# Gram matrices of the GLA intra-chunk attention levels computed as diagonal half-chunk blocks

A Trainium2 kernel in raw Bass, reviewed for correctness before it was run.

## The reference

~~~python
import math, functools
import jax, jax.numpy as jnp
from jax import lax
import numpy as np
D_MODEL = 2048
BATCH = 1
SEQ = 512
DEPTH = 1
DEC_BATCH = 8
DEC_SEQ = 4
PAST_LEN = 4096
PAGE_SIZE = 128
N_META = 16
NORM_EPS = 1e-6
A_WIDTH = D_MODEL
A_HEAD = 64
A_HEADS = A_WIDTH // A_HEAD
DECAY_LORA = max(32, int(round(1.8 * D_MODEL ** 0.5 / 32)) * 32)
AAA_LORA = max(32, int(round(1.8 * D_MODEL ** 0.5 / 32)) * 32)
LNX_EPS = 64e-5
B_HEADS = 4
B_KDIM = D_MODEL // 2
B_VDIM = D_MODEL
B_HK = B_KDIM // B_HEADS
B_HV = B_VDIM // B_HEADS
GATE_LORA = 16
GATE_TAU = 16.0
CHUNK = 64
SHIFT_COLS = 3 * A_WIDTH + DECAY_LORA + AAA_LORA
SHIFT_SPLITS = (A_WIDTH, 2 * A_WIDTH, 3 * A_WIDTH, 3 * A_WIDTH + DECAY_LORA)
REST_SIZES = (A_WIDTH, B_KDIM, B_KDIM, B_VDIM, GATE_LORA, B_VDIM, D_MODEL, D_MODEL)
REST_SPLITS = tuple(int(i) for i in np.cumsum(REST_SIZES)[:-1])
N_COLS = SHIFT_COLS + sum(REST_SIZES)
kernel_name = "hybrid_rwkv7_gla_gated_decoder_step"
def _rms_norm(x, g):
    xf = x.astype(jnp.float32)
    y = xf * lax.rsqrt(jnp.mean(xf * xf, axis=-1, keepdims=True) + NORM_EPS)
    return (y * g.astype(jnp.float32)).astype(x.dtype)
def _rwkv7_branch(zs, za, state, buf, mu, w0, w2, a0, a2, k_k, k_a, r_k, lnx_w, lnx_b):
    n, t, _ = zs.shape
    f32 = jnp.float32
    zf = zs.astype(f32)
    prev = jnp.concatenate([buf[:, None, :].astype(f32), zf[:, :-1]], axis=1)
    xs = zf + (prev - zf) * mu.astype(f32)
    r, k, v, w_lo, a_lo = jnp.split(xs, SHIFT_SPLITS, axis=-1)
    w = -jax.nn.softplus(-(w0 + jnp.tanh(w_lo) @ w2)) - 0.5
    decay = jnp.exp(-jnp.exp(w))
    a = jax.nn.sigmoid(a0 + a_lo @ a2)
    hd = lambda u: u.reshape(n, t, A_HEADS, A_HEAD)
    kk = hd(k * k_k)
    kk = kk / jnp.maximum(jnp.sqrt(jnp.sum(kk * kk, axis=-1, keepdims=True)), 1e-12)
    k = k * (1.0 + (a - 1.0) * k_a)
    r, k, v, decay, a = hd(r), hd(k), hd(v), hd(decay), hd(a)
    a_vec = -kk
    b_vec = kk * a
    def step(S, inp):
        r_t, w_t, k_t, v_t, a_t, b_t = inp
        sa = jnp.einsum('nhvk,nhk->nhv', S, a_t)
        S = S * w_t[:, :, None, :] + sa[..., None] * b_t[:, :, None, :] + v_t[..., None] * k_t[:, :, None, :]
        return S, jnp.einsum('nhvk,nhk->nhv', S, r_t)
    seq = tuple(jnp.swapaxes(u, 0, 1) for u in (r, decay, k, v, a_vec, b_vec))
    s_fin, y = lax.scan(step, state.astype(f32), seq)
    y = jnp.swapaxes(y, 0, 1)
    mean = jnp.mean(y, axis=-1, keepdims=True)
    var = jnp.mean(jnp.square(y - mean), axis=-1, keepdims=True)
    y = ((y - mean) * lax.rsqrt(var + LNX_EPS)).reshape(n, t, A_WIDTH) * lnx_w + lnx_b
    bonus = jnp.sum(r * k * r_k.astype(f32), axis=-1, keepdims=True) * v
    y = (y + bonus.reshape(n, t, A_WIDTH)) * jax.nn.silu(za.astype(f32))
    return y.astype(zs.dtype), s_fin, zs[:, -1]
def _gla_branch(q, k, v, g_lo, zb, state, gk_w2, gk_b, norm_w, front):
    n, t, _ = q.shape
    f32 = jnp.float32
    g = jax.nn.log_sigmoid(g_lo.astype(f32) @ gk_w2 + gk_b) / GATE_TAU
    q = q.astype(f32) * (B_HK ** -0.5)
    total = front + t
    c = min(CHUNK, total)
    n_chunks = -(-total // c)
    back = n_chunks * c - total
    def prep(u, d):
        u = jnp.pad(u.astype(f32), ((0, 0), (front, back), (0, 0)))
        return u.reshape(n, n_chunks, c, B_HEADS, d).transpose(1, 0, 3, 2, 4)
    mask = jnp.tril(jnp.ones((c, c), dtype=bool))[:, :, None]
    def step(S, inp):
        qc, kc, vc, gc = inp
        b = jnp.cumsum(gc, axis=2)
        o = jnp.einsum('nhtk,nhkv->nhtv', qc * jnp.exp(b), S)
        diff = b[:, :, :, None, :] - b[:, :, None, :, :]
        dec = jnp.exp(jnp.where(mask, diff, -jnp.inf))
        att = jnp.einsum('nhtk,nhsk,nhtsk->nhts', qc, kc, dec)
        o = o + jnp.einsum('nhts,nhsv->nhtv', att, vc)
        b_last = b[:, :, -1:, :]
        S = S * jnp.exp(b_last)[:, :, 0, :, None] + jnp.einsum('nhsk,nhsv->nhkv', kc * jnp.exp(b_last - b), vc)
        return S, o
    s_fin, o = lax.scan(step, state.astype(f32), (prep(q, B_HK), prep(k, B_HK), prep(v, B_HV), prep(g, B_HK)))
    o = o.transpose(1, 0, 3, 2, 4).reshape(n, n_chunks * c, B_HEADS, B_HV)[:, front:front + t]
    o = o * lax.rsqrt(jnp.mean(o * o, axis=-1, keepdims=True) + NORM_EPS) * norm_w.astype(f32)
    o = o.reshape(n, t, B_VDIM) * jax.nn.silu(zb.astype(f32))
    return o.astype(zb.dtype), s_fin
def _trunk(x, st_rwkv, st_shift, st_gla, gla_front, params):
    (norm_pre, w_in, rwkv_mu, rwkv_w0, rwkv_w2, rwkv_a0, rwkv_a2, rwkv_k_k, rwkv_k_a, rwkv_r_k,
     rwkv_lnx_w, rwkv_lnx_b, gla_gk_w2, gla_gk_b, gla_norm_w, w_out, norm_post) = params
    new_r, new_s, new_g = [], [], []
    for l in range(DEPTH):
        h = _rms_norm(x, norm_pre[l])
        z = h @ w_in[l]
        zs = z[..., :SHIFT_COLS]
        za, qb, kb, vb, glo, zb, ga, gb = jnp.split(z[..., SHIFT_COLS:], REST_SPLITS, axis=-1)
        oa, sr, ss = _rwkv7_branch(zs, za, st_rwkv[l], st_shift[l], rwkv_mu[l], rwkv_w0[l], rwkv_w2[l],
                                   rwkv_a0[l], rwkv_a2[l], rwkv_k_k[l], rwkv_k_a[l], rwkv_r_k[l],
                                   rwkv_lnx_w[l], rwkv_lnx_b[l])
        ob, sg = _gla_branch(qb, kb, vb, glo, zb, st_gla[l], gla_gk_w2[l], gla_gk_b[l], gla_norm_w[l], gla_front)
        m = jax.nn.sigmoid(ga) * oa + jax.nn.sigmoid(gb) * ob
        x = x + _rms_norm(m @ w_out[l], norm_post[l])
        new_r.append(sr.astype(x.dtype))
        new_s.append(ss.astype(x.dtype))
        new_g.append(sg.astype(x.dtype))
    return x, jnp.stack(new_r), jnp.stack(new_s), jnp.stack(new_g)
def setup_inputs(seed: int = 0) -> dict:
    key = jax.random.key(seed)
    ks = jax.random.split(key, 24)
    nrm = lambda k, s, sc: jax.random.normal(k, s, jnp.float32) * sc
    D = D_MODEL
    return {
        "x_prompt": nrm(ks[0], (BATCH, SEQ, D), 1.0),
        "x_sample": nrm(ks[1], (DEC_BATCH, DEC_SEQ, D), 1.0),
        "state_rwkv": nrm(ks[2], (DEPTH, DEC_BATCH, A_HEADS, A_HEAD, A_HEAD), 0.5),
        "state_shift": nrm(ks[3], (DEPTH, DEC_BATCH, SHIFT_COLS), 1.0),
        "state_gla": nrm(ks[4], (DEPTH, DEC_BATCH, B_HEADS, B_HK, B_HV), 1.0),
        "meta_tokens": nrm(ks[5], (N_META, D), 1.0),
        "norm_pre": 1.0 + nrm(ks[6], (DEPTH, D), 0.05),
        "w_in": nrm(ks[7], (DEPTH, D, N_COLS), D ** -0.5),
        "rwkv_mu": jax.random.uniform(ks[8], (DEPTH, SHIFT_COLS), jnp.float32, 0.0, 1.0),
        "rwkv_w0": jax.random.uniform(ks[9], (DEPTH, A_WIDTH), jnp.float32, -6.0, 0.0),
        "rwkv_w2": nrm(ks[10], (DEPTH, DECAY_LORA, A_WIDTH), DECAY_LORA ** -0.5),
        "rwkv_a0": nrm(ks[11], (DEPTH, A_WIDTH), 0.1),
        "rwkv_a2": nrm(ks[12], (DEPTH, AAA_LORA, A_WIDTH), AAA_LORA ** -0.5),
        "rwkv_k_k": 0.85 + nrm(ks[13], (DEPTH, A_WIDTH), 0.05),
        "rwkv_k_a": 1.0 + nrm(ks[14], (DEPTH, A_WIDTH), 0.05),
        "rwkv_r_k": nrm(ks[15], (DEPTH, A_HEADS, A_HEAD), 0.1),
        "rwkv_lnx_w": 1.0 + nrm(ks[16], (DEPTH, A_WIDTH), 0.05),
        "rwkv_lnx_b": nrm(ks[17], (DEPTH, A_WIDTH), 0.01),
        "gla_gk_w2": nrm(ks[18], (DEPTH, GATE_LORA, B_KDIM), GATE_LORA ** -0.5),
        "gla_gk_b": nrm(ks[19], (DEPTH, B_KDIM), 0.1),
        "gla_norm_w": 1.0 + nrm(ks[20], (DEPTH, B_HV), 0.05),
        "w_out": nrm(ks[21], (DEPTH, D, D), D ** -0.5),
        "norm_post": 1.0 + nrm(ks[22], (DEPTH, D), 0.05),
    }
def reference(x_prompt, x_sample, state_rwkv, state_shift, state_gla, meta_tokens, norm_pre, w_in, rwkv_mu,
              rwkv_w0, rwkv_w2, rwkv_a0, rwkv_a2, rwkv_k_k, rwkv_k_a, rwkv_r_k, rwkv_lnx_w, rwkv_lnx_b,
              gla_gk_w2, gla_gk_b, gla_norm_w, w_out, norm_post):
    params = (norm_pre, w_in, rwkv_mu, rwkv_w0, rwkv_w2, rwkv_a0, rwkv_a2, rwkv_k_k, rwkv_k_a, rwkv_r_k,
              rwkv_lnx_w, rwkv_lnx_b, gla_gk_w2, gla_gk_b, gla_norm_w, w_out, norm_post)
    dt = x_prompt.dtype
    meta = jnp.broadcast_to(meta_tokens.astype(dt)[None], (x_prompt.shape[0], N_META, D_MODEL))
    xp = jnp.concatenate([meta, x_prompt], axis=1)
    bp = x_prompt.shape[0]
    z_rwkv = jnp.zeros((DEPTH, bp, A_HEADS, A_HEAD, A_HEAD), dt)
    z_shift = jnp.zeros((DEPTH, bp, SHIFT_COLS), dt)
    z_gla = jnp.zeros((DEPTH, bp, B_HEADS, B_HK, B_HV), dt)
    hp, p_rwkv, p_shift, p_gla = _trunk(xp, z_rwkv, z_shift, z_gla, CHUNK - N_META, params)
    y_prompt = hp[:, N_META:]
    y_sample, s_rwkv, s_shift, s_gla = _trunk(x_sample, state_rwkv, state_shift, state_gla, 0, params)
    return (y_prompt, y_sample, p_rwkv, p_shift, p_gla, s_rwkv, s_shift, s_gla)
_drawn_inputs = setup_inputs
def setup_inputs(seed=0):
    import zlib
    import numpy as np
    out = dict(_drawn_inputs(seed))
    spreads = {}
    factors = {'rwkv_lnx_b': 8.0}
    for name, (base, spread) in spreads.items():
        noise = np.random.default_rng([zlib.crc32(name.encode()), seed]).standard_normal(out[name].shape)
        drawn = base * np.exp(spread * noise) if base else spread * noise
        out[name] = __import__('jax').numpy.asarray(drawn.astype(out[name].dtype))
    for name, factor in factors.items():
        out[name] = (out[name] * factor).astype(out[name].dtype)
    return out
~~~

## The kernel before

This version passed the check below.

Parts that the change does not touch are left out, as marked.

~~~python
from contextlib import ExitStack
from itertools import chain
import numpy as np
import concourse.bass as bass
from concourse import mybir
F32 = mybir.dt.float32
F32R = mybir.dt.float32r
I32 = mybir.dt.int32
ACT = mybir.ActivationFunctionType
ALU = mybir.AluOpType
MUL, ADD, SUB, MIN, MAX = ALU.mult, ALU.add, ALU.subtract, ALU.min, ALU.max
ds = bass.ds
P = 128
D = 2048
KT = D // P
META, SEQ, NSEQ, TS = 16, 512, 8, 4
TP = META + SEQ
T = TP + NSEQ * TS
TOK = T - META
HALF = T // 2
C = 64
NC = 9
NF = 8
TAIL = TP - NF * C
NPAIRS = NSEQ // 2
LAST = T - NF * C
GC = 128
GF = 4
GN = GF + 1
HEAD, LORA, GLORA = 64, 96, 16
SHIFT = 3 * D + 2 * LORA
NPAIR = D // P
BH, BK_, BV = 4, 256, 512
COL_ZA = SHIFT
COL_Q = COL_ZA + D
COL_K = COL_Q + D // 2
COL_V = COL_K + D // 2
COL_GLO = COL_V + D
COL_ZB = COL_GLO + GLORA
COL_GA = COL_ZB + D
COL_GB = COL_GA + D
ZW = 1 + TP + NSEQ * (TS + 1)
DV, DS, DG = 59, 11, 5
DED = 2
DCV, DCS, DCG = 66, 24, 3
DECAY = -0.5 * float(np.exp(-0.5))
class Signal:
    def __init__(self, ctx, nc, name, per=0):
        self.sem, self.name, self.per = ctx.enter_context(nc.semaphore(name)), name, per
# ... lines 50 to 60 left out
def build(nc, x_prompt, x_sample, state_rwkv, state_shift, state_gla, meta_tokens, norm_pre, w_in, rwkv_mu, rwkv_w0,
# ... lines 62 to 64 left out
    with ctx:
        def sb(name, shape, dt=F32):
            return ctx.enter_context(nc.sbuf_tensor(name, shape, dt))
        def sig(name, per=0):
            return Signal(ctx, nc, name, per)
        psum = ctx.enter_context(nc.psum_tensor("psum", [P, 8, 512], F32))
# ... lines 71 to 87 left out
        ARENA = (212863 - 71680 - 8192 - 32768 - 1024 - 768 - 192 - 1600 - 1800 - 4480 - 2240 - 16 - 512) // 4
        arena = sb("arena", [P, ARENA])
        ob_dram = nc.dram_tensor("ob_dram", [NPAIR, P, T], F32, kind="Internal").ap()
        m_dram = nc.dram_tensor("m_dram", [NPAIR, P, T], F32, kind="Internal").ap()
# ... lines 92 to 105 left out
        GK_B, NORM_W, MU_LO = 160, 168, 172
# ... lines 107 to 111 left out
        class Projection:
# ... lines 113 to 123 left out
            def split_hi(self, eng, i, mine, t, width=P, landed=None):
                for half in range(2):
                    eng.wait_ge(self.loaded[half].sem, self.loaded[half].at(i, landed or 16 * (t + 1)))
                    eng.wait_ge(self.half.sem, self.half.at(i, 2 * (t - 1)))
                    ks = slice(half * KT // 2, (half + 1) * KT // 2)
# ... lines 129 to 131 left out
            def split_lo(self, eng, i, mine, t, width=P, halves=(0, 1)):
                for half in halves:
# ... lines 134 to 138 left out
                    eng.wait_ge(self.lo.sem, self.lo.next(i))
            def steps(self, pe, i, t, width=P, first=0, tokens=HALF, base=0):
                for half in range(2):
                    cols = slice(first + half * tokens, first + (half + 1) * tokens)
                    for k in range(KT):
                        if k == 0:
# ... lines 145 to 153 left out
                        yield
            def two_halves(self, pe, t, banks, first, tokens, whole):
                pe.wait_ge(self.lo.sem, self.lo.at(0, 2 * t + 2))
                if t > 1:
                    pe.wait_ge(self.evacuated.sem, self.evacuated.at(0, 2 * t - 2))
                    pe.sem_inc(waited.sem, 1)
                for n in range(2 * KT):
                    half, k = (n // KT, n % KT) if whole else (n % 2, n // 2)
                    cols = slice(first + half * tokens, first + (half + 1) * tokens)
                    hi, lo = w_hi[t % 2][:, k, :], w_lo[t % 2][:, k, :]
                    out = bank[banks[half]][:, 0:tokens]
# ... lines 165 to 203 left out
        def token_shift(eng, i, mine, z, out, mu, n=P, done=None, scratch=None):
# ... lines 205 to 211 left out
            eng.wait_ge(mine.sem, mine.next(i))
            signal = done or mine
            eng.scalar_tensor_tensor(out=seqs(out)[0:n], in0=seqs(scratch)[0:n], scalar=mu, in1=z5[0:n, :, 1:],
                                          op0=MUL, op1=ADD).then_inc(signal.sem, 1)
# ... lines 216 to 229 left out
        q_s = exp_
        att = ar(GN, GC)
        kd_rows = ar(GN, BK_)
        span_start = ar(T)
# ... lines 234 to 241 left out
        gstate = [ar(2, BV) for _ in range(2)]
        sstate = [ar(2, BV) for _ in range(3)] + [gstate[(GF - 1) % 2]]
        q_tail = [ar(LAST) for _ in range(2)]
        ends = ar(2, GN + NSEQ)
        level_mask = ar(7, GC)
        member_c = ar(NPAIRS)
        ones = ar(P)
# ... lines 249 to 255 left out
        LEVELS = (1, 2, 4, 8, 16, 32, 64, 128)
        MAIN = NF * C
        LAST_HEAD = BH - 1
        SEQ_BANKS = ((4, 5), (7, 3))
# ... lines 260 to 268 left out
        TILES = (D, 0, 2 * D, COL_ZA, COL_GA, COL_GB)
# ... lines 270 to 300 left out
        def span_ends(x):
            return ((x[:, 0:GF * GC].rearrange("p (c t) -> p c t", c=GF), slice(0, GF)),
                    (x[:, GF * GC:TP].unsqueeze(1), slice(GF, GN)), (seqs(x), slice(GN, GN + NSEQ)))
        def restart():
            for s in own_signals:
                if s is not masks and s is not v_first and s is not s_first:
                    s.count = 0
        with nc.Block() as block:
            @block.sync
            def _(sp):
# ... lines 311 to 334 left out
                def load(i, t):
                    n = t % 12
                    first, step, n = ((COL_K, BK_, n), (COL_Q, BK_, n - 2), (COL_V, BV, n - 4), (COL_ZB, BV, n - 8))[
                        0 if n < 2 else 1 if n < 4 else 2 if n < 8 else 3]
                    pc.load(sp, i, t, lambda h: w_in[0, h * D // 2:(h + 1) * D // 2, ds(i * step + (first + t // 12 * step + n * P), P)])
                for t in range(5):
                    load(0, t)
# ... lines 342 to 351 left out
            def _(pool):
# ... lines 353 to 410 left out
                for n, level in enumerate(LEVELS):
                    if n:
# ... lines 413 to 415 left out
                        for sign, base in ((1, 0), (-1, level // 2 - 1)):
                            pool.affine_select(out=m, in_=m, compare_op=ALU.is_ge, fill=0.0, base=base,
                                               pattern=[[-sign * level, GC // level], [0, level // 2]], channel_multiplier=sign).then_inc(mine.sem, 1)
                            pool.wait_ge(mine.sem, mine.next(i))
                pool.memset(member_c, 1.0).then_inc(mine.sem, 1)
# ... lines 421 to 446 left out
                pool.wait_ge(mine.sem, mine.next(i))
                pool.memset(v_rows[:, GF, :], 0.0).then_inc(mine.sem, 1)
                pool.wait_ge(mine.sem, mine.next(i))
                pool.tensor_copy(span_start, chunk_start[:, :]).then_inc(mine.sem, 1)
                pool.wait_ge(mine.sem, mine.next(i))
                pool.memset(span_start[:, 0:GF * GC].rearrange("p (c t) -> p c t", c=GF)[:, :, C:C + 1], 1.0).then_inc(mine.sem, 1)
                pool.wait_ge(mine.sem, mine.next(i))
                pool.memset(att, 0.0).then_inc(mine.sem, 1)
# ... lines 455 to 468 left out
                def head_of(i, last=False):
# ... lines 470 to 494 left out
                    load_state(3)
                    pool.dma_start(p_gla[0, 0, ds(i, 1)].rearrange("h (n k) v -> k (h n) v", n=2), gstate[GF % 2]).then_inc(store_p.sem, 16)
                    for s in range(NSEQ):
                        pool.wait_ge(s8_next.sem, s8_next.at(i, s + 1))
# ... lines 499 to 521 left out
            def _(act):
# ... lines 523 to 612 left out
                def head_of(i, last=False):
# ... lines 614 to 634 left out
                    def kd_to_sbuf(n):
                        act.wait_ge(kd_turned.sem, kd_turned.at(i, n + 1))
                        for b in range(2):
                            chunks, w = (slice(GF, GN), LAST) if b else (slice(0, GF), GC)
                            signal = kd_rows_ready if b else mine
                            copy(kd_rows[0:w, chunks, n * P:(n + 1) * P],
                                 bank[4 + b][0:w, 0:(chunks.stop - chunks.start) * P].rearrange("p (c k) -> p c k", k=P)).then_inc(signal.sem, 1)
                            act.wait_ge(signal.sem, signal.next(i))
                    def o_to_sbuf(c):
                        act.wait_ge(o_done.sem, o_done.at(i, c + 1))
                        copy(o_all[:, :, c * GC:(c + 1) * GC], bank[2 + c % 2].rearrange("p (n t) -> p n t", n=4)).then_inc(o_read.sem, 1)
                        act.wait_ge(o_read.sem, o_read.next(i))
                    def more(t):
# ... lines 648 to 752 left out
            def _(dve):
# ... lines 754 to 831 left out
                def head_of(i, last=False):
                    restart()
                    mine = v_order
                    def take(level):
# ... lines 836 to 839 left out
                        signal = mine if w else level_taken
                        dve.copy_predicated(att[:, 0:GF, :], bc(m, GF).bitcast(I32), bank[2].rearrange("p (c t) -> p c t", c=GF)).then_inc(signal.sem, 1)
                        dve.wait_ge(signal.sem, signal.next(i))
                        if w:
                            dve.sem_inc(waited.sem, 1)
                            dve.copy_predicated(att[0:w, GF, 0:w], m[0:w, 0:w].bitcast(I32), bank[3][0:w, 0:w]).then_inc(level_taken.sem, 1)
                            dve.wait_ge(level_taken.sem, level_taken.next(i))
                    def diff(level):
                        L = LEVELS[level]
# ... lines 849 to 853 left out
                    def factors(level):
                        L = LEVELS[level]
# ... lines 856 to 861 left out
                    def rows(n):
                        dve.wait_ge(v_turned.sem, v_turned.at(i, n + 1))
                        for b in range(2):
                            chunks, w = (slice(GF, GN), LAST) if b else (slice(0, GF), GC)
                            signal = v_rows_ready if b else mine
                            dve.tensor_copy(v_rows[0:w, chunks, n * P:(n + 1) * P],
# ... lines 868 to 1013 left out
                            gate_scan(i, mine, 1, n)
                    dve.wait_ge(tail_root.sem, tail_root.at(i, 1))
                    dve.reciprocal(rs_tail, rs_tail).then_inc(mine.sem, 1)
                    dve.wait_ge(mine.sem, mine.next(i))
                    tt(gz_tail, gz_tail, bc(rs_tail, 4), MUL).then_inc(mine.sem, 1)
                    dve.wait_ge(mine.sem, mine.next(i))
                    tt(gz_tail, gz_tail, params[:, NORM_W:NORM_W + 4].unsqueeze(2).to_broadcast([P, 4, LAST]), MUL).then_inc(mine.sem, 1)
                    dve.wait_ge(mine.sem, mine.next(i))
                    tt(o_all[:, :, MAIN:T], o_all[:, :, MAIN:T], gz_tail, MUL).then_inc(merged.sem, 1)
                    dve.wait_ge(merged.sem, merged.next(i))
                    if not last:
                        mine.close()
                for i in range(BH):
                    head_of(i, last=i == LAST_HEAD)
            @block.tensor
            def _(pe):
                pe.sem_inc(pb.evacuated.sem, 2)
                pe.sem_inc(pc.evacuated.sem, 2)
                mm, tr = pe.matmul, pe.transpose
                pe.wait_ge(a_ones.sem, 1)
                def turn_tokens(t):
                    n = rows_of[t]
                    pe.wait_ge(a_xs.sem, t + 1)
                    for g in range(4):
                        if t:
                            pe.wait_ge(a_lo.sem, 4 * (t - 1) + g + 1)
                        for k in range(4):
                            m = tr(bank[4 + g][:, k * P:k * P + n], x_in[t][0:n, (4 * g + k) * P:(4 * g + k + 1) * P], ident[0:n, 0:n])
                        m.then_inc(a_tr.sem, 1)
                def turn_parameters():
                    pe.wait_ge(load_c.sem, load_c.total)
                    for n, (b, at, w) in enumerate(((2, 0, P), (2, P, 64), (3, 0, P), (3, P, P), (3, 2 * P, P))):
                        m = tr(bank[b][:, at:at + w], prow[0:w, n, :], ident[0:w, 0:w])
                    m.then_inc(a_par.sem, 1)
                turn_tokens(0)
                turn_tokens(1)
                turn_tokens(2)
                turn_parameters()
                turn_tokens(3)
                pe.wait_ge(a_lo.sem, 12)
                fill = pb.steps(pe, 0, 0, widths[0])
                for _ in range(KT):
                    next(fill)
                turn_tokens(4)
                pe.wait_ge(a_lo.sem, 20)
                for _ in fill:
                    pass
                pe.wait_ge(a_parc.sem, 2)
                for _ in pb.steps(pe, 0, 1, widths[1], base=2):
                    pass
                pe.wait_ge(pb.evacuated.sem, pb.evacuated.at(0, 2))
                def gate_logits(i, head, n):
                    if n == 0:
                        pe.wait_ge(load_gk.sem, load_gk.at(i, 16 * head + 16))
                        pe.sem_inc(waited.sem, 1)
                        if head:
                            pe.wait_ge(s8_next.sem, s8_next.at(i, NSEQ))
                            pe.sem_inc(waited.sem, 1)
                    for half in range(2):
                        m = mm(bank[6 - 2 * n + half][:, 0:HALF], gk_w[LORA:LORA + GLORA, n * P:(n + 1) * P], gate_low[:, half * HALF:(half + 1) * HALF],
                               start=True, stop=True)
                    m.then_inc(gk_done.sem, 1)
                fill = pc.steps(pe, 0, 0)
                for _ in range(KT):
                    next(fill)
                gate_logits(0, 0, 0)
                gate_logits(0, 0, 1)
                for _ in fill:
                    pass
                for t in range(1, 4):
                    pc.whole(pe, 0, t)
                pe.wait_ge(masks.sem, masks.count)
                def rwkv_tiles():
                    steps = chain(*(pd.steps(pe, 0, t) for t in range(3)))
                    for half in range(2):
                        pe.wait_ge(pc.evacuated.sem, pc.evacuated.at(LAST_HEAD, 23 + half))
                        pe.sem_inc(pd.evacuated.sem, 1)
                        for _ in range(KT):
                            next(steps)
                            yield
                    yield from steps
                def head_of(i, last=False):
                    fill = chain(*(pc.steps(pe, i, t) for t in range(4, 12 if last else 16)), rwkv_tiles() if last else ())
                    def run(n):
                        for _ in range(n):
                            next(fill, None)
                    def gram_level(level):
                        L = LEVELS[level]
                        if level == 0:
                            pe.wait_ge(pc.evacuated.sem, pc.evacuated.at(i, 8))
                            pe.sem_inc(waited.sem, 1)
                            pe.wait_ge(tail_root.sem, tail_root.at(i, 0))
                            pe.sem_inc(waited.sem, 1)
                        else:
                            pe.wait_ge(level_taken.sem, level_taken.at(i, level))
                            pe.sem_inc(waited.sem, 1)
                            pe.wait_ge(level_ready.sem, level_ready.at(i, level))
                            pe.sem_inc(waited.sem, 1)
                        for c in range(GN):
                            w = GC if c < GF else LAST if L <= TS else TAIL if L <= TAIL else 0
                            at = slice(c * GC, c * GC + w)
                            for n in range(2):
                                if w:
                                    left, right = (qk[n], qk[n]) if level else (k_g[n], q_g[n])
                                    m = mm(bank[2 + c // GF][0:w, c % GF * GC:c % GF * GC + w], left[:, at], right[:, at], start=(n == 0), stop=(n == 1))
                        m.then_inc(level_done.sem, 1)
                    def turn_rows(x, signal):
                        for c in range(GN):
                            w = GC if c < GF else LAST
                            m = tr(bank[4 + c // 4][0:w, c % 4 * P:(c % 4 + 1) * P], x[:, c * GC:c * GC + w], ident[:, :])
                        m.then_inc(signal.sem, 1)
                    def turn_v(n):
                        pe.wait_ge(pc.evacuated.sem, pc.evacuated.at(i, 2 * (4 + n) + 2))
                        pe.sem_inc(waited.sem, 1)
                        if n:
                            pe.wait_ge(v_rows_ready.sem, v_rows_ready.at(i, n))
                            pe.sem_inc(waited.sem, 1)
                        turn_rows(v_b[n % 2], v_turned)
                    run(10)
                    for level in range(8):
                        gram_level(level)
                        if level in (2, 4, 5, 7):
                            turn_v((2, 4, 5, 7).index(level))
                        run(20)
                    pe.wait_ge(v_rows_ready.sem, v_rows_ready.at(i, 4))
                    pe.sem_inc(waited.sem, 1)
                    pe.wait_ge(kd_ready.sem, kd_ready.at(i, 1))
                    pe.sem_inc(waited.sem, 1)
                    turn_rows(qk[0], kd_turned)
                    run(6)
                    pe.wait_ge(kd_ready.sem, kd_ready.at(i, 2))
                    pe.sem_inc(waited.sem, 1)
                    pe.wait_ge(kd_rows_ready.sem, kd_rows_ready.at(i, 1))
                    pe.sem_inc(waited.sem, 1)
                    turn_rows(qk[1], kd_turned)
                    run(6)
                    pe.wait_ge(kd_rows_ready.sem, kd_rows_ready.at(i, 2))
                    pe.sem_inc(waited.sem, 1)
                    pe.wait_ge(level_taken.sem, level_taken.at(i, 8))
                    pe.sem_inc(waited.sem, 1)
                    pe.wait_ge(q_s_ready.sem, q_s_ready.at(i, 2))
                    pe.sem_inc(waited.sem, 1)
                    kv = lambda n: slice(n * P, (n + 1) * P)
                    for c in range(GN):
                        w = GC if c < GF else TAIL
                        if c >= 2:
                            pe.wait_ge(s_ready.sem, s_ready.at(i, c - 1))
                            pe.sem_inc(waited.sem, 1)
                        for n in range(2):
                            m = mm(bank[4 + 2 * (c % 2) + n], kd_rows[0:w, c, kv(n)], v_rows[0:w, c, :], start=True, stop=True)
                        m.then_inc(ds_done.sem, 1)
                        if c:
                            pe.wait_ge(s_ready.sem, s_ready.at(i, c))
                            pe.sem_inc(waited.sem, 1)
                        if c == GF:
                            break
                        if c >= 2:
                            pe.wait_ge(o_read.sem, o_read.at(i, c - 1))
                            pe.sem_inc(waited.sem, 1)
                        for n in range(4):
                            out = bank[2 + c % 2][:, n * GC:(n + 1) * GC]
                            if c:
                                for k in range(2):
                                    mm(out, gstate[(c - 1) % 2][:, k, kv(n)], q_s[k][:, c * GC:(c + 1) * GC], start=(k == 0), stop=False)
                            m = mm(out, v_rows[:, c, kv(n)], att[:, c, :], start=(c == 0), stop=True)
                        m.then_inc(o_done.sem, 1)
                        run(18)
                    run(4)
                    pe.wait_ge(s_ready.sem, s_ready.at(i, GF))
                    pe.sem_inc(waited.sem, 1)
                    mm(bank[6], pick, v_rows[0:LAST, GF, :], start=True, stop=True)
                    for n in range(4):
                        m = mm(bank[7][32 * n:32 * n + 32, 0:P], pick[:, 32 * n:32 * n + 32], kd_rows[0:LAST, GF, kv(n % 2)], start=True, stop=True)
                    m.then_inc(rows8_done.sem, 1)
                    run(6)
                    pe.wait_ge(o_read.sem, o_read.at(i, GF - 1))
                    pe.sem_inc(waited.sem, 1)
                    pe.wait_ge(tails_ready.sem, tails_ready.at(i, 1))
                    pe.sem_inc(waited.sem, 1)
                    o8 = [bank[2][:, n * LAST:(n + 1) * LAST] for n in range(4)]
                    for n in range(4):
                        for k in range(2):
                            m = mm(o8[n], gstate[(GF - 1) % 2][:, k, kv(n)], q_tail[k], start=(n == 0 and k == 0), stop=False, skip_group_check=True)
                    m.then_inc(o8_begun.sem, 1)
                    pe.wait_ge(v_8_ready.sem, v_8_ready.at(i, 1))
                    pe.sem_inc(waited.sem, 1)
                    for p in range(NPAIRS):
                        for s in (2 * p, 2 * p + 1):
                            pe.wait_ge(load_s8[s % 4].sem, load_s8[s % 4].at(i, 16 * (s // 4 + 1)))
                            pe.sem_inc(waited.sem, 1)
                        for odd in range(2):
                            for n in range(2):
                                at, s = 32 * (2 * odd + n), 2 * p + odd
                                m = mm(bank[6][at:at + 32], q_pad[:, n, s, :], sstate[s % 4][:, n, :], start=(p == 0), stop=(p == NPAIRS - 1))
                        if p == NPAIRS - 1:
                            m.then_inc(o_rows_done.sem, 1)
                        pe.wait_ge(kd_pair_ready.sem, kd_pair_ready.at(i, p + 1))
                        pe.sem_inc(waited.sem, 1)
                        if p:
                            pe.wait_ge(s8_next.sem, s8_next.at(i, 2 * p))
                            pe.sem_inc(waited.sem, 1)
                        else:
                            pe.wait_ge(s_ready.sem, s_ready.at(i, GN))
                            pe.sem_inc(waited.sem, 1)
                            pe.wait_ge(o_read.sem, o_read.at(i, GF))
                            pe.sem_inc(waited.sem, 1)
                        if p == 1:
                            pe.wait_ge(root.sem, root.at(i, 1))
                            pe.sem_inc(waited.sem, 1)
                        for odd in range(2):
                            for n in range(2):
                                rows = slice(32 * (2 * odd + n), 32 * (2 * odd + n) + 32)
                                m = mm(bank[SEQ_BANKS[odd][n]], kd_pair[p % 2][rows], v_8[rows], start=True, stop=True)
                        m.then_inc(ds8_done.sem, 1)
                        run(10)
                        if p == 0:
# ... lines 1230 to 1232 left out
                            pe.sem_inc(waited.sem, 1)
                            mm(bank[3], ones, qk[0][:, 0:MAIN], start=True, stop=True).then_inc(sq_summed.sem, 1)
                        run(8)
                    pe.wait_ge(o_rows_ready.sem, o_rows_ready.at(i, 1))
                    pe.sem_inc(waited.sem, 1)
                    for n in range(4):
                        mm(o8[n][:, TAIL:LAST], o_rows8[:, kv(n)], place, start=False, stop=False, skip_group_check=True)
                    for n in range(4):
                        m = mm(o8[n], v_rows[:, GF, kv(n)], att[:, GF, 0:LAST], start=False, stop=True, skip_group_check=True)
                    m.then_inc(o_done.sem, 1)
                    if not last:
# ... lines 1244 to 1343 left out
        M_EARLY = 4
# ... lines 1345 to 1369 left out
        LAST_TURN = NPAIR - 1
        CROSSED = 4
        CHUNK_ORDER = (4, 0, 5, 1, 6, 2, 7, 3, 8)
# ... lines 1373 to 1375 left out
        MERGE_AT = 4
# ... lines 1377 to 1383 left out
        with nc.Block() as block:
# ... lines 1385 to 1395 left out
            def _(pool):
                def seed(eng, i, mine, t):
                    seeded.count = t if t < 6 else t - 3
                    first = (16, 0, 32)[t % 6] + t // 6
                    pool.tensor_copy(shift_buffers(z_[t % 2])[:, :, 0],
                                     shift_in[:, 0:384].rearrange("p (s j) -> p s j", j=48)[:, :, ds(i + first, 1)].rearrange(
                                         "p s j -> p (s j)")).then_inc(seeded.sem, 1)
                    eng.wait_ge(seeded.sem, seeded.next(i))
# ... lines 1404 to 1684 left out
            def _(dve):
# ... lines 1686 to 1692 left out
                def turn_of(i, last=False):
# ... lines 1694 to 1752 left out
                    for g in range(3):
                        dve.wait_ge(gram_done.sem, gram_done.at(i, g + 1))
                        cs, first, n = ((slice(0, 4), 2, 4), (slice(4, 8), 6, 4), (slice(NF, NC), 2, 1))[g]
                        for h in range(2):
                            signal = gram_read if h else mine
                            tt(gram[:, cs, h, :], bank[first + h][:, 0:n * P].rearrange("p (c t) -> p c t", c=n), bc(causal[:, g // 2, :], n), MUL).then_inc(signal.sem, 1)
                            dve.wait_ge(signal.sem, signal.next(i))
                    dve.wait_ge(decays_ready.sem, decays_ready.at(i, 1))
# ... lines 1761 to 1892 left out
            def _(pe):
                def turn_of(i, last=False):
# ... lines 1895 to 1900 left out
                    for n in range(2):
                        for half in range(2):
                            m = mm(bank[2 + 2 * n + half][:, 0:HALF], lora_w[n][0:LORA, :], lora[n][:, half * HALF:(half + 1) * HALF],
                                   start=True, stop=True)
                        m.then_inc(low_done.sem, 1)
                    def head_sums(x, b, signal):
                        for half in range(2):
                            m = mm(bank[b + half][:, 0:HALF], head_ones[:, :], x[:, half * HALF:(half + 1) * HALF], start=True, stop=True)
                        m.then_inc(signal.sem, 1)
                    fill = chain(*(pd.steps(pe, i, t) for t in (2, 3)[i == 0:]))
# ... lines 1911 to 1938 left out
                    def grams(g, cs, banks):
                        for c in cs:
                            for h in range(2):
                                at = (c % 4) * P
                                m = mm(bank[banks[h]][:, at:at + P], b_k[head[h], c, :], a_r[head[h], c, :], start=True, stop=True)
                        m.then_inc(gram_done.sem, 1)
                    def turn_v(cs, out):
# ... lines 1946 to 1948 left out
                    def half_of(c, h, crossed):
                        return head[1 - h if crossed and c < CROSSED else h]
                    def each(b, left, right, signal=None, crossed=(1, 1), keep=False):
                        for c in CHUNK_ORDER:
                            for identity in ((False, True) if keep and c < CROSSED else (False,)):
                                for h in range(2):
                                    out = pair(b, c, 1)[half_of(c, h, crossed[1])]
                                    at = half_of(c, h, crossed[0])
                                    m = mm(out, eye2[at] if identity else left(c)[at], right(c)[at], start=not identity,
                                           stop=identity or not keep or c >= CROSSED)
                        if signal:
                            m.then_inc(signal.sem, 1)
# ... lines 1961 to 1977 left out
                    for s in range(NSEQ):
                        for h in range(2):
                            m = mm(bank[5][head[h], 5 * C:6 * C], a8g[head[h], 1 + s, :], s8[head[h], s, :], start=(s == 0), stop=(s == NSEQ - 1),
                                   skip_group_check=True)
                    m.then_inc(a_rows_done.sem, 1)
                    pe.wait_ge(gram_read.sem, gram_read.at(i, 2))
# ... lines 1984 to 1990 left out
                    for c in CHUNK_ORDER:
                        rows = pq_rows[c < CROSSED]
                        for h in range(2):
                            m = mm(pair(2, c, 1)[half_of(c, h, 1)], gram[rows, c, h, 0:C],
                                   uv[rows, c, 64 * h:64 * h + 64], start=True, stop=True)
                    m.then_inc(from_v_done.sem, 1)
                    pe.wait_ge(af_read.sem, af_read.at(i, 1))
# ... lines 1998 to 2021 left out
                    each(4, of(x2), of(t2), inv_mm, crossed=(0, 1))
                    each(2, of(t2), of(inv), inv_mm, crossed=(0, 1), keep=True)
                    run(4)
                    pe.wait_ge(inv_a.sem, inv_a.at(i, 2))
# ... lines 2026 to 2030 left out
                    pe.sem_inc(waited.sem, 1)
                    each(2, of(t_d), of(inv), inv_mm, crossed=(1, 0), keep=True)
                    run(4)
                    pe.wait_ge(inv_a.sem, inv_a.at(i, 3))
                    pe.sem_inc(waited.sem, 1)
                    pe.wait_ge(inv_b.sem, inv_b.at(i, 4))
                    pe.sem_inc(waited.sem, 1)
                    each(2, of(x2), of(inv), inv_mm, crossed=(0, 1), keep=True)
                    run(4)
                    for n in range(2):
# ... lines 2041 to 2053 left out
                    for c in CHUNK_ORDER:
                        for h in range(2):
                            m = mm(bank[2 + 3 * h + c // 4][pq_rows[c >= CROSSED], c % 4 * P:(c % 4 + 1) * P], inv[half_of(c, h, 1), c, :], af[half_of(c, h, 1), c, :], start=True, stop=True)
                    m.then_inc(pq_done.sem, 1)
                    run(5)
# ... lines 2059 to 2062 left out
                    for c in CHUNK_ORDER:
                        rows = pq_rows[c >= CROSSED] if c < NF else slice(0, TAIL)
                        for h in range(2):
                            m = mm(bank[2 + c // 4][head[h], c % 4 * P:(c % 4 + 1) * P], p_t[rows, h, c, :], gram[rows, c, h, :], start=True, stop=True)
                    m.then_inc(map_done.sem, 1)
                    pe.wait_ge(tail_ready.sem, tail_ready.at(i, 1))
                    pe.sem_inc(waited.sem, 1)
                    for c in range(NC):
                        for h in range(2):
                            right = uv[:, c, 64 * h:64 * h + 64] if c < NF else uv_tail[:, 64 * h:64 * h + 64]
                            m = mm(bank[5 + c // NF][head[h], c % NF * C:(c % NF + 1) * C], gram[:, c, h, 0:C], right, start=True, stop=True)
                    m.then_inc(gain_done.sem, 1)
                    for c in range(NF):
                        for h in range(2):
                            mm(bank[7][head[h], c * C:(c + 1) * C], uv[:, c, 64 * h:64 * h + 64], gram[:, c, h, C:P], start=(c == 0), stop=False,
                               skip_group_check=True)
                    run(4)
                    for c in range(1, NC):
# ... lines 2081 to 2090 left out
                        before = n_t[:, 0, :] if c == 1 else states[:, c - 1, :]
                        mm(bank[2][:, 0:C], m_t[:, c - 1, :], before, start=True, stop=True).then_inc(s_done.sem, 1)
                        run(2)
                    for c in range(1, NF):
                        for h in range(2):
                            before = n_t[head[h], 0, :] if c == 1 else states[head[h], c - 1, :]
                            mm(bank[7][head[h], c * C:(c + 1) * C], before, a_r[head[h], c, C:P], start=False, stop=True, skip_group_check=True)
                    for h in range(2):
                        mm(bank[6][head[h], C:C + LAST], uv[:, NF, 64 * h:64 * h + 64], gram[:, NF, h, C:C + LAST], start=True, stop=False,
                           skip_group_check=True)
                    for h in range(2):
                        mm(bank[6][head[h], C:C + TAIL], states[head[h], NF - 1, :], a_r[head[h], NF, C:C + TAIL], start=False, stop=False,
                           skip_group_check=True)
                    for s in range(NSEQ):
                        at = TAIL + s * TS
                        for h in range(2):
                            m = mm(bank[6][head[h], C + at:C + at + TS], s8[head[h], s, :], a_r[head[h], NF, C + at:C + at + TS], start=False,
                                   stop=(s == NSEQ - 1), skip_group_check=True)
                    m.then_inc(y_state.sem, 1)
                    run(4)
                    for h in range(2):
                        pe.wait_ge(uv8_ready.sem, uv8_ready.at(i, h + 1))
                        pe.sem_inc(waited.sem, 1)
                        m = mm(bank[3][head[h], :], gram[:, NF, h, 0:C], uv8[h], start=True, stop=True)
                    m.then_inc(s8_done.sem, 1)
                    run(10)
# ... lines 2117 to 2157 left out
        TURNS = NPAIR // 2
# ... lines 2159 to 2315 left out
def kernel(**inputs):
# ... lines 2317 to 2323 left out
    aps = {name: nc.dram_tensor(f"in_{name}_dram", value.shape, F32, kind="ExternalInput").ap() for name, value in data.items()}
    aps |= {name: nc.dram_tensor(f"out_{name}_dram", shape, F32, kind="ExternalOutput").ap() for name, shape in shapes.items()}
# ... lines 2326 to 2331 left out
~~~

## The change

For each of the eight levels, `gram_level` builds the k·q products of every 128-token chunk in PSUM, and the vector engine then copies the entries that the level's mask selects into `att`. A level with block length at most 64 selects only pairs inside one 64-token half, so the two cross-half quarters of each product are never used. The change issues two 64×64 matmuls on the diagonal for such chunks. It keeps the full product for level length 128 and the single short product for the tail chunk.

~~~diff
--- before.py
+++ after.py
@@ -1110,13 +1110,15 @@
                             pe.wait_ge(level_ready.sem, level_ready.at(i, level))
                             pe.sem_inc(waited.sem, 1)
                         for c in range(GN):
                             w = GC if c < GF else LAST if L <= TS else TAIL if L <= TAIL else 0
-                            at = slice(c * GC, c * GC + w)
+                            spans = ((0, w),) if L == GC or w < GC else ((0, GC // 2), (GC // 2, GC))
                             for n in range(2):
-                                if w:
+                                for first, end in spans if w else ():
+                                    at = slice(c * GC + first, c * GC + end)
                                     left, right = (qk[n], qk[n]) if level else (k_g[n], q_g[n])
-                                    m = mm(bank[2 + c // GF][0:w, c % GF * GC:c % GF * GC + w], left[:, at], right[:, at], start=(n == 0), stop=(n == 1))
+                                    m = mm(bank[2 + c // GF][first:end, c % GF * GC + first:c % GF * GC + end], left[:, at], right[:, at],
+                                           start=(n == 0), stop=(n == 1), skip_group_check=True)
                         m.then_inc(level_done.sem, 1)
                     def turn_rows(x, signal):
                         for c in range(GN):
                             w = GC if c < GF else LAST
~~~

## The check

The check is the build for the chip, then a run in the instruction-level simulator with its race detector on. The run must end, and the outputs must be finite and agree with the reference within bounds. The ways it can end:

A. it passes
B. a data race: two accesses to the same memory (SBUF, PSUM or DRAM) that nothing orders, a PSUM bank conflict among them
C. a semaphore race: a wait that different increments can meet, or an increment or clear that is not ordered with a wait and can change what the wait sees
D. deadlock or hang: instructions wait on each other for ever, whether the build finds the cycle, the simulator stops, or the run times out
E. NaN or inf turns up in an output or on the way
F. wrong values: finite, but they differ from the reference by more than the check allows
G. a read of memory that was never written or still holds another tile's data, or an access out of bounds
H. the build refuses the kernel: no space, an operand or instruction that the hardware rules do not allow, or a check of the builder such as low-precision accumulation
I. the chip stops the program with an error

## The review, before the run

**Masks against computed blocks.** The affine selects give level L rows in the first half of an L-block and columns in its second half (`pattern=[[-sign * level, GC // level], [0, level // 2]]`). For L ≤ 64 every selected pair lies in rows and columns 0:64 or 64:128. For L = 128 the test `L == GC` keeps the full span. All selected values are still computed.

**Tail chunk.** LAST = 560 − 512 = 48 and TAIL = 16, both below GC, so there is one span `(0, w)` as before. With w = 0 no matmul is issued. The reader `bank[3][0:w, 0:w]` is unaffected.

**Accumulation.** The order is n=0 low, n=0 high, n=1 low, n=1 high, so two groups are open in one bank. They write partitions 0:64 and 64:128, which are different quadrants. The Trainium skill's PSUM page says a start clears bits only in the bank and quadrants written, so n=1 adds correctly. The already passing `each` interleaves halves in the same way.

**Operands.** K is 128, M is 64, and the output starts at partition 0 or 64. The kernel already does this in `mm(bank[3][head[h], :], gram[:, NF, h, 0:C], uv8[h], ...)`. Left and right slices have equal width, and the output is 64×64.

**Semaphores.** `m.then_inc(level_done.sem, 1)` still sits on the last matmul issued, once per level, eight per head. No wait was touched. The next level still waits for `level_taken` before it overwrites bank 2, and the o matmuls wait for `level_taken.at(i, 8)`. No new race or cycle appears.

**What the reader touches.** This place deserves the least trust. The consumer was not narrowed: `dve.copy_predicated(att[:, 0:GF, :], bc(m, GF).bitcast(I32), bank[2].rearrange("p (c t) -> p c t", c=GF))` still takes all 128 partitions and all 512 columns of bank 2. Before the change, level 0 wrote every one of those elements. Now levels 0 to 6 leave rows 0:64 × columns 64:128 and rows 64:128 × columns 0:64 of each chunk unwritten. Half of the bank therefore holds whatever was there before.

From head 1 on that is finite. The o matmuls of the previous head covered bank 2 with four 128-column outputs, and level 7 covered it too.

In head 0 the earlier PE writers of bank 2 are few:
- `turn_parameters` writes columns 0:128 and 128:192.
- `pb.steps(pe, 0, 1, widths[1], base=2)` has `tokens=HALF` = 280, so it reaches at most column 280, on `widths[1]` partitions.
- `turn_tokens` uses banks 4–7, and `gate_logits` uses 6, 7, 4 and 5.
- `pc.steps` keeps the default `base=0`.

Chunk 2's upper-right block is rows 0:64 × columns 320:384, and chunk 3's is columns 448:512. Their lower-left blocks start at columns 256 and 384. Apart from columns 256:280, no visible instruction writes any of these before the first level's copy.

The simulator fills such memory with NaN. The predicate is zero there, so `att` (zeroed by `pool.memset(att, 0.0)`) would keep its values and the arithmetic would be right. The read itself is still of never-written PSUM, and a check on instruction inputs stops at head 0, level 0. Two things could save it: an input check that ignores masked-off elements, or a full-bank write of bank 2 in the omitted ScalarE or VectorE setup. No shown line supplies either.

**Numerics.** The selected products have the same operands and the same two-term accumulation, so no drift is expected.

A safe form would write bank 2 once before head 0, keep level 0 full, or narrow the copy to the diagonal blocks.

Chances: A 0.32, B 0.03, C 0.01, D 0.01, E 0.19, F 0.03, G 0.38, H 0.02, I 0.01.

Forecast: G.

## The result

The version read memory that it had not written, or went out of bounds.

~~~text
RuntimeError: Attempt to read data for psum tensor psum (id: 1) accessed memory that's partially uninitialized
~~~

## The repair

A later version passed the same check. Against the failing version:

~~~diff
--- before.py
+++ after.py
@@ -1105,19 +1105,19 @@
                             pe.wait_ge(tail_root.sem, tail_root.at(i, 0))
                             pe.sem_inc(waited.sem, 1)
                         else:
                             pe.wait_ge(level_taken.sem, level_taken.at(i, level))
                             pe.sem_inc(waited.sem, 1)
                             pe.wait_ge(level_ready.sem, level_ready.at(i, level))
                             pe.sem_inc(waited.sem, 1)
                         for c in range(GN):
                             w = GC if c < GF else LAST if L <= TS else TAIL if L <= TAIL else 0
-                            spans = ((0, w),) if L == GC or w < GC else ((0, GC // 2), (GC // 2, GC))
+                            spans = ((0, w),) if L == GC or w < GC or level + i == 0 else ((0, GC // 2), (GC // 2, GC))
                             for n in range(2):
                                 for first, end in spans if w else ():
                                     at = slice(c * GC + first, c * GC + end)
                                     left, right = (qk[n], qk[n]) if level else (k_g[n], q_g[n])
                                     m = mm(bank[2 + c // GF][first:end, c % GF * GC + first:c % GF * GC + end], left[:, at], right[:, at],
                                            start=(n == 0), stop=(n == 1), skip_group_check=True)
                         m.then_inc(level_done.sem, 1)
                     def turn_rows(x, signal):
                         for c in range(GN):
~~~

## Why

The fault is a writer that was narrowed while its reader was not. `spans = ((0, w),) if L == GC or w < GC else ((0, GC // 2), (GC // 2, GC))` makes every level with L below 128 write only two 64×64 blocks per full chunk. These are rows 0:64 × columns 0:64 and rows 64:128 × columns 64:128 of the chunk's 128 columns in bank 2. The other two quarters, half of the bank over four chunks, are no longer written by levels 0 to 6.

The vector engine still takes the whole bank after each level: `dve.copy_predicated(att[:, 0:GF, :], bc(m, GF).bitcast(I32), bank[2].rearrange("p (c t) -> p c t", c=GF))`. That operand covers 128 partitions and 512 columns. The mask decides what lands in `att`; it does not shrink the access.

In head 0 the first such copy follows level 0, so the question is what had written bank 2 by then. `turn_parameters` writes columns 0:192. The projection with `base=2` works on 280-token halves, so by that count it should reach column 280 at most in a bank. `turn_tokens` writes banks 4 to 7, and `gate_logits` writes 6, 7, 4 and 5.

Level 0 itself now adds only the diagonal blocks. Among the printed writers, none reaches these parts:
- rows 0:64 × columns 320:384 and 448:512;
- rows 64:128 × columns 280:320 and 384:448.

The copy therefore reads a bank that is part written and part not, which fits the message "partially uninitialized" on tensor `psum`. Before the change, level 0 was a full 128×128 product for each of the four chunks, so it filled the bank before that copy.

The repair adds one term: `or level + i == 0`. Both numbers are non-negative, so it holds only for level 0 of head 0. There the span is again `((0, w),)`, and four full products fill bank 2 before the first copy.

After that no element of the bank is unwritten. Levels 1 to 6 of head 0, and levels 0 to 6 of later heads, read old but written values outside their blocks. Level 7 and the o matmuls for chunks 0 and 2 (`bank[2 + c % 2]`, four outputs of 128 columns) also rewrite the whole bank.

This cures the uninitialised read. It does not stop the copy from reading entries that the current level did not produce. Those are harmless because the mask drops them. The version before the change already depended on that: each of its levels filled bank 2 with products outside its mask, and it passed.

The passing version still issues the two blocks at every other level below 128, with `skip_group_check=True` and the same slice expressions, so none of these is a fault in itself. The two blocks fail only where they precede a read of a bank that nothing has filled. The tail chunk plays no part: it keeps one span, and its reader takes only `bank[3][0:w, 0:w]`.

The message names neither the instruction nor the elements. That it was the level 0 copy of head 0 is inferred from the one-term repair and from that copy being the first to follow level 0. The exact unwritten region is not settled, because part of the body of `steps`, the definition of `pc.whole` and much of the setup on other engines are left out.

## On a chip

Probably only the checker objects. The Trainium skill's PSUM page says a first kernel in a fresh process reads 0.0 and later ones read what the previous kernel left, and the mask drops those entries; that masked-off entries are dropped rests on the code and on the earlier version's pass. Not run on a chip.

## The review in hindsight

The forecast was right, and so was the cause. The deciding step was to leave the matmuls, which are sound, and ask what the unchanged consumer touches: `bank[2].rearrange("p (c t) -> p c t", c=GF)` is the full bank. Listing the earlier writers of bank 2 with their column limits then showed that chunks 2 and 3 had blocks that no printed line fills. Separating head 0 from later heads was also right, and "keep level 0 full" is the repair that passed, there limited to head 0.

A gap remains in the list of writers. It names `pc.steps` but not `pc.whole(pe, 0, t)`, which also runs before head 0. The banks of that call are in lines left out, so the list could not be closed from the print, and the review should have said so. The result does not turn on it.

## What to carry to other kernels

When a producer is cut down to the entries that a mask will select, compare its new footprint with the access pattern of every reader, and not with the mask alone. A predicated copy still reads its whole source operand, and the simulator checks that read. Ask it for the first trip separately: later trips may be covered by leftovers from earlier ones, while the first has only what the setup wrote. One full write before that reader's first trip was enough here.
